# A change to a kernel

A Trainium2 kernel in Tile for eight cores. Each change is traced through the code before it is run; then its result is given, and at the end why.

## The inputs

From the reference program:

~~~python
D_MODEL = 1024
BATCH = 1
SEQ = 256
DEPTH = 1
CHUNK = 64
Q_BLOCK = 128
RET_HEADS = 4
RET_HEAD_DIM = 128
RET_WIDTH = RET_HEADS * RET_HEAD_DIM
FOX_HEADS = 8
FOX_HEAD_DIM = 64
FOX_WIDTH = FOX_HEADS * FOX_HEAD_DIM
MIX_WIDTH = RET_WIDTH + FOX_WIDTH
IN_PROJ_WIDTH = 4 * RET_WIDTH + 3 * FOX_WIDTH + FOX_HEADS
ROPE_BASE = 10000.0
N_EXPERTS = 32
TOP_K = 4
D_FF = D_MODEL
SWIGLU_ALPHA = 1.702
SWIGLU_LIMIT = 7.0
EXPERT_BLOCK = 256
RMS_EPS = 1e-5
GN_EPS = 1e-5
kernel_name = "hybrid_retention_fox_moe_block"
_drawn_inputs = setup_float32
def setup_float32(seed: int = 0) -> dict:
    key = jax.random.key(0)
    ks = jax.random.split(key, 14)
    f32 = jnp.float32
    x = jax.random.normal(ks[0], (BATCH, SEQ, D_MODEL), f32)
    norm_mix_g = 1.0 + 0.02 * jax.random.normal(ks[1], (DEPTH, D_MODEL), f32)
    w_in = jax.random.normal(ks[2], (DEPTH, D_MODEL, IN_PROJ_WIDTH), f32) * D_MODEL ** -0.5
    b_forget = jax.random.uniform(ks[3], (DEPTH, FOX_HEADS), f32, minval=1.0, maxval=6.0)
    w_out = jax.random.normal(ks[4], (DEPTH, MIX_WIDTH, D_MODEL), f32) * MIX_WIDTH ** -0.5
    norm_ffn_g = 1.0 + 0.02 * jax.random.normal(ks[5], (DEPTH, D_MODEL), f32)
    w_router = jax.random.normal(ks[6], (DEPTH, D_MODEL, N_EXPERTS), f32) * D_MODEL ** -0.5
    b_router = 0.01 * jax.random.normal(ks[7], (DEPTH, N_EXPERTS), f32)
    w_exp_in = jax.random.normal(ks[8], (DEPTH, N_EXPERTS, D_MODEL, 2 * D_FF), f32) * D_MODEL ** -0.5
    b_exp_in = 0.01 * jax.random.normal(ks[9], (DEPTH, N_EXPERTS, 2 * D_FF), f32)
    w_exp_out = jax.random.normal(ks[10], (DEPTH, N_EXPERTS, D_FF, D_MODEL), f32) * D_FF ** -0.5
    b_exp_out = 0.01 * jax.random.normal(ks[11], (DEPTH, N_EXPERTS, D_MODEL), f32)
    norm_final_g = 1.0 + 0.02 * jax.random.normal(ks[12], (D_MODEL,), f32)
    return {"x": x, "norm_mix_g": norm_mix_g, "w_in": w_in, "b_forget": b_forget,
            "w_out": w_out, "norm_ffn_g": norm_ffn_g, "w_router": w_router,
            "b_router": b_router, "w_exp_in": w_exp_in, "b_exp_in": b_exp_in,
            "w_exp_out": w_exp_out, "b_exp_out": b_exp_out, "norm_final_g": norm_final_g}
def setup_float32(seed=0):
    import zlib
    import numpy as np
    out = dict(_drawn_inputs(seed))
    spreads = {}
    factors = {'b_exp_in': 8.0, 'b_exp_out': 8.0, 'norm_final_g': 2.886}
    for name, (base, spread) in spreads.items():
        noise = np.random.default_rng([zlib.crc32(name.encode()), seed]).standard_normal(out[name].shape)
        drawn = base * np.exp(spread * noise) if base else spread * noise
        out[name] = __import__('jax').numpy.asarray(drawn.astype(out[name].dtype))
    for name, factor in factors.items():
        out[name] = (out[name] * factor).astype(out[name].dtype)
    return out
def setup_inputs():
    return {k: jnp.asarray(v).astype(jnp.bfloat16) for k, v in setup_float32(0).items()}
~~~

## The kernel

This version passes the check below.

~~~python
import numpy as np
import concourse.bass as bass
from concourse import mybir
F32 = mybir.dt.float32
F16 = mybir.dt.float16
BF = mybir.dt.bfloat16
A = mybir.AluOpType
AF = mybir.ActivationFunctionType
AX = mybir.AxisListType
E8 = ("core_a", "core_b", "hbm")
CAP = 64
def input_shard_spec():
    return {
        "w_out": (None, None, E8),
        "w_router": (None, E8, None),
        "w_exp_in": (None, E8, None, None),
        "b_exp_in": (None, E8, None),
        "w_exp_out": (None, E8, None, None),
        "b_exp_out": (None, E8, None),
    }
def _consts():
    S = 256
    half = 64
    inv = 10000.0 ** (-np.arange(half, dtype=np.float32) / np.float32(half))
    ang = np.arange(S, dtype=np.float32)[:, None] * inv[None, :].astype(np.float32)
    cos, sin = np.cos(ang).T, np.sin(ang).T
    cos2 = np.concatenate([cos, cos], 0)
    sin2 = np.concatenate([-sin, sin], 0)
    cs = np.concatenate([cos2, sin2], 1)[0:64].astype(np.float16)
    return cs
def kernel(tc, ins, outs):
    nc = tc.nc
    G = [list(range(8))]
    cs_np = _consts()
    cs_d = nc.inline_tensor(cs_np, name="csc")
    x_d, out_d = ins["x"], outs[0]
    pid_sp = nc.sync.partition_id()
    pid_v = nc.vector.partition_id()
    with (
        tc.sbuf_pool(name="keep", bufs=1) as kp,
        tc.sbuf_pool(name="wts", bufs=1) as wp,
        tc.sbuf_pool(name="wk", bufs=2) as wk,
        tc.psum_pool(name="psA", bufs=3) as psA,
        tc.psum_pool(name="psY", bufs=1) as psY,
        tc.psum_pool(name="psC", bufs=4) as psC,
        nc.allow_non_contiguous_dma(reason="small"),
        nc.allow_low_precision(reason="fp16 intermediates"),
    ):
        cnt = [0]
        fr_guard = tc.sbuf_pool(name="front", bufs=1)
        fr = fr_guard.__enter__()
        cur = [fr]
        def T(shape, dt, name, pool=None):
            return (pool or cur[0]).tile(shape, dt, name=name)
        def K(shape, dt, name):
            return kp.tile(shape, dt, name=name)
        def PA(shape, dt=F32):
            cnt[0] += 1
            return psA.tile(shape, dt, name=f"pa{cnt[0]}", tag="A")
        def PC(shape, dt=F32):
            cnt[0] += 1
            return psC.tile(shape, dt, name=f"pc{cnt[0]}", tag="C")
        def PY(shape, dt=F32):
            cnt[0] += 1
            return psY.tile(shape, dt, name=f"py{cnt[0]}", tag="Y")
        identb = K([128, 128], BF, "identb")
        nc.gpsimd.memset(identb[:], 1.0)
        nc.gpsimd.affine_select(identb[:], identb[:], pattern=[[-1, 128]], compare_op=A.is_equal, fill=0.0, base=0, channel_multiplier=1)
        ident = K([128, 128], F16, "ident")
        nc.gpsimd.tensor_copy(ident[:], identb[:])
        ident32 = K([128, 128], F32, "ident32")
        nc.gpsimd.tensor_copy(ident32[:], identb[:])
        nhalf = K([128, 2], F32, "nhalf")
        nc.gpsimd.memset(nhalf[:], -0.5)
        ones32 = T([128, 256], F32, "ones32")
        nc.gpsimd.memset(ones32[:], 1.0)
        perm = T([128, 128], F16, "perm")
        nc.gpsimd.tensor_copy(perm[:, 0:64], identb[:, 64:128])
        nc.gpsimd.tensor_copy(perm[:, 64:128], identb[:, 0:64])
        mneg = T([128, 128], BF, "mneg")
        nc.gpsimd.memset(mneg[:], 0.0)
        nc.gpsimd.affine_select(mneg[:], mneg[:], pattern=[[-1, 128]], compare_op=A.is_ge, fill=-1e30, base=0, channel_multiplier=1)
        ones16 = K([128, 128], F16, "ones16")
        nc.gpsimd.memset(ones16[:], 1.0)
        tri = K([128, 128], F16, "tri")
        nc.gpsimd.memset(tri[:], 1.0)
        nc.gpsimd.affine_select(tri[:], tri[:], pattern=[[1, 128]], compare_op=A.is_ge, fill=0.0, base=0, channel_multiplier=-1)
        trio = T([128, 256], F32, "trio")
        nc.gpsimd.memset(trio[:], 1.0)
        nc.gpsimd.tensor_copy(trio[:, 0:128], tri[:])
        iota = K([128, CAP], F16, "iota")
        nc.gpsimd.iota(iota[:], [[1, CAP]], base=1, channel_multiplier=0, allow_small_or_imprecise_dtypes=True)
        bsum = K([128, 4, 32], F32, "bsum")
        nc.gpsimd.tensor_tensor(bsum[:, 0], ident32[:, 0:32], ident32[:, 32:64], A.add)
        for j in range(2, 4):
            nc.gpsimd.tensor_tensor(bsum[:, 0], bsum[:, 0], ident32[:, 32 * j : 32 * j + 32], A.add)
        for j in range(1, 4):
            nc.gpsimd.tensor_copy(bsum[:, j], bsum[:, 0])
        sel1 = K([128, 4, 64], BF, "sel1")
        nc.gpsimd.memset(sel1[:], 1.0)
        nc.gpsimd.affine_select(sel1[:], sel1[:], pattern=[[-1, 4], [0, 64]], compare_op=A.is_equal, fill=0.0, base=0, channel_multiplier=1)
        sel2 = K([128, 4, 64], BF, "sel2")
        nc.gpsimd.memset(sel2[:], 2.0)
        nc.gpsimd.affine_select(sel2[:], sel2[:], pattern=[[-1, 4], [0, 64]], compare_op=A.is_equal, fill=0.0, base=0, channel_multiplier=1)
        b1 = K([128, 2048], BF, "b1")
        b2 = K([128, 1024], BF, "b2")
        nc.vector.memset(b1[:], 0.0)
        nc.vector.memset(b2[:], 0.0)
        order = tc.manual_schedule(engines={mybir.EngineType.SP})
        order.__enter__()
        xs = T([128, 2, 1024], BF, "xs")
        nc.sync.dma_start(out=xs[:, 0], in_=x_d[0, 0:128, :])
        nc.sync.dma_start(out=xs[:, 1], in_=x_d[0, 128:256, :])
        g8 = T([16, 128], BF, "g8")
        nc.sync.dma_start(out=g8[0:8], in_=ins["norm_mix_g"][0].rearrange("(k p) -> k p", p=128))
        nc.sync.dma_start(out=g8[8:16], in_=ins["norm_ffn_g"][0].rearrange("(k p) -> k p", p=128))
        w1v = [ins["w_exp_in"][0, e].rearrange("(k p) f -> p k f", p=128) for e in range(4)]
        w2v = [ins["w_exp_out"][0, e].rearrange("(k p) f -> p k f", p=128) for e in range(4)]
        wl = []
        W1 = {}
        W2 = {}
        def wload(src, shape, nm, last=False):
            t = wp.tile(shape, BF, name=nm, tag="w", bufs=27)
            m = shape[1] // 2
            for a, b in ((0, 4), (4, 6), (6, 8)) if last else ((0, m), (m, 2 * m)):
                i = nc.sync.dma_start(out=t[:, a:b], in_=src[:, a:b])
                if len(wl) >= 5:
                    tc.add_manual_dep(
                        i.ins, wl[-5].ins.name,
                        mybir.DependencyInfo(mybir.DependencyClass.Sync, mybir.DependencyReason.DATA),
                        reason="throttle",
                    )
                wl.append(i)
            return t
        def load1(e):
            for i in range(4):
                for gl in range(2):
                    if (e, i, gl) not in W1:
                        c0 = gl * 1024 + i * 256
                        W1[e, i, gl] = wload(w1v[e][:, :, c0 : c0 + 256], [128, 8, 256], f"w1_{e}_{i}_{gl}", (e, gl) in ((1, 0), (2, 0)) and i < 3)
        def load2(e):
            for i in range(4):
                if e < 3:
                    W2[e, i] = wload(w2v[e][:, 2 * i : 2 * i + 2, :], [128, 2, 1024], f"w2_{e}_{i}")
                else:
                    W2[e, i] = wload(w2v[e][:, :, 256 * i : 256 * i + 256], [128, 8, 256], f"w2_{e}_{i}", i == 3)
        W1[0, 0, 0] = wload(w1v[0][:, :, 0:256], [128, 8, 256], "w1_0_0_0")
        cst = T([128, 512], F16, "cst")
        nc.sync.dma_start(out=cst[0:64], in_=cs_d[:, :])
        W1[0, 0, 1] = wload(w1v[0][:, :, 1024:1280], [128, 8, 256], "w1_0_0_1")
        wi = ins["w_in"][0].rearrange("(k p) f -> p k f", p=128)
        wA = T([128, 8, 512], BF, "wA")
        ty = (pid_sp % 7) * 512
        for q in range(4):
            nc.sync.dma_start(out=wA[:, 2 * q : 2 * q + 2, :], in_=wi[:, 2 * q : 2 * q + 2, bass.ds(ty, 512)])
        wz = T([128, 8], BF, "wz")
        nc.sync.dma_start(out=wz[:], in_=ins["w_in"][0, bass.ds(pid_sp * 128, 128), 3584:3592])
        bfz = T([1, 8], BF, "bfz")
        nc.sync.dma_start(out=bfz[:], in_=ins["b_forget"][0:1, :])
        W1[0, 1, 0] = wload(w1v[0][:, :, 256:512], [128, 8, 256], "w1_0_1_0")
        wr = T([128, 32], BF, "wr")
        nc.sync.dma_start(out=wr[:], in_=ins["w_router"][0])
        load1(0)
        wo_r = T([128, 4, 128], BF, "wo_r")
        nc.sync.dma_start(out=wo_r[:], in_=ins["w_out"][0, 0:512, :].rearrange("(h p) c -> p h c", p=128))
        wo_f = T([64, 8, 128], BF, "wo_f")
        nc.sync.dma_start(out=wo_f[:], in_=ins["w_out"][0, 512:1024, :].rearrange("(h p) c -> p h c", p=64))
        br = K([16, 32], BF, "br")
        nc.sync.dma_start(out=br[:], in_=ins["b_router"][0:1, :].to_broadcast([16, 32]))
        load2(0)
        nc.sync.dma_start(out=b1[0:4], in_=ins["b_exp_in"][0])
        nc.sync.dma_start(out=b2[0:4], in_=ins["b_exp_out"][0])
        load1(1)
        load2(1)
        load1(2)
        load2(2)
        load1(3)
        load2(3)
        gfin = K([96, 256], BF, "gfin")
        gfin3 = K([32, 256], BF, "gfin3")
        gf = ins["norm_final_g"][:].unsqueeze(0)
        for j in range(4):
            nc.sync.dma_start(out=gfin[32 * j : 32 * j + 32] if j < 3 else gfin3[:], in_=gf[:, j * 256 : j * 256 + 256].to_broadcast([32, 256]))
        order.__exit__(None, None, None)
        cosk, sink = cst[:, 0:256], cst[:, 256:512]
        RP = K([128, 8, 258], F16, "RP")
        allfox = K([64, 8, 256], F16, "allfox")
        allret = K([128, 8, 128], F16, "allret")
        allh = K([128, 8, 2, 128], F16, "allh")
        alllg = K([16, 8, 66], F32, "alllg")
        gall = K([128, 66], F32, "gall")
        recv = [K([128, 2, n], F16, f"recv{d}") for d, n in enumerate((512, 256, 256))]
        finall_t = K([128, 8, 256], BF, "finall")
        finall = [finall_t[32 * d : 32 * d + 32] for d in range(4)]
        with tc.collective(
            replica_groups=G,
            shared_outs=[RP[:], allfox[:], allret[:], allh[:], alllg[:], gall[:], recv[0][:], recv[1][:], recv[2][:], finall_t[:]],
            sems=13,
        ) as cc:
            def send(dst, src, i, **kw):
                inc = cc.remote_dma_broadcast_einops(dst, src, remote_sem=cc.sems[i], **kw)
                return lambda: cc.wait_inc(cc.sems[i], inc, acquire=[dst])
            def bcast(dst, src, i, **kw):
                send(dst, src, i, **kw)()
            def rsq(out, in_):
                n = in_.shape[-1]
                nc.gpsimd.tensor_scalar(out[:], in_, 1e-5, None, A.add)
                nc.gpsimd.tensor_tensor(out[:], out[:], nhalf[:, 0:n], A.pow)
            front_order = tc.manual_schedule(engines={mybir.EngineType.PE, mybir.EngineType.DVE, mybir.EngineType.Activation, mybir.EngineType.Pool})
            front_order.__enter__()
            p = PY([128, 128])
            for _ in range(14):
                nc.tensor.matmul(p[:], lhsT=identb[:], rhs=identb[:], start=True, stop=True)
            ss = T([128, 2], F32, "ss")
            junk = K([128, 1024], BF, "junk")
            for tt in range(2):
                nc.scalar.activation(junk[:], xs[:, tt], AF.Square, scale=1.0 / 32, accum_out=ss[:, tt : tt + 1])
            r1 = T([128, 2], F32, "r1")
            rsq(r1, ss[:])
            pts = [PA([128, 4, 256], BF) for _ in range(2)]
            g16 = PA([128, 16], BF)
            gT = K([128, 16], F32, "gT")
            uT = T([128, 8, 256], F16, "uT")
            rbc = T([128, 2, 128], F32, "rbc")
            rB = T([128, 256], F32, "rB")
            def tr(k2, tt):
                for k in range(4):
                    kk = k2 * 4 + k
                    nc.tensor.transpose(pts[k2][:, k, tt * 128 : tt * 128 + 128], xs[:, tt, kk * 128 : kk * 128 + 128], identb[:])
            tr(0, 0)
            nc.tensor.transpose(g16[:], g8[:], identb[0:16, 0:16])
            tr(1, 0)
            tr(0, 1)
            tr(1, 1)
            nc.vector.tensor_copy(gT[:], g16[:])
            for k in range(8):
                if k in (1, 4, 6):
                    nc.scalar.activation(uT[:, k], pts[k // 4][:, k % 4], AF.Copy, scale=gT[:, k : k + 1])
                else:
                    nc.vector.tensor_scalar(uT[:, k], pts[k // 4][:, k % 4], gT[:, k : k + 1], None, A.mult)
            uTo = T([128, 256], F16, "uTo")
            nc.vector.tensor_copy(uTo[:].unsqueeze(1), uT[:, bass.ds(pid_v, 1)])
            for tt in range(2):
                nc.vector.tensor_scalar(rbc[:, tt], ones32[:, 0:128], r1[:, tt : tt + 1], None, A.mult)
            pj = [PC([128, 256]) for _ in range(4)]
            for k in range(8):
                if k == 6:
                    p = PA([128, 256])
                    for tt in range(2):
                        nc.tensor.matmul(p[:, tt * 128 : tt * 128 + 128], lhsT=rbc[:, tt], rhs=ident32[:], start=True, stop=True)
                    nc.vector.tensor_copy(rB[:], p[:])
                if k == 7:
                    pz = PY([128, 2, 8])
                    for tt in range(2):
                        nc.tensor.matmul(pz[:, tt], lhsT=uTo[:, tt * 128 : tt * 128 + 128], rhs=wz[:], start=True, stop=True)
                for j in (3, 0, 1, 2):
                    nc.tensor.matmul(pj[j][:], lhsT=wA[:, k, j * 128 : j * 128 + 128], rhs=uT[:, k], start=(k == 0), stop=(k == 7))
            P16 = T([128, 8, 258], F16, "P16")
            pj3 = T([128, 256], F32, "pj3")
            for tt in range(2):
                nc.vector.tensor_scalar(P16[:, :, 256 + tt], pz[:, tt], r1[:, tt : tt + 1], None, A.mult)
            nc.scalar.copy(pj3[:], pj[3][:])
            nc.gpsimd.tensor_tensor(P16[:, 6, 0:256], pj3[:], rB[:], A.mult)
            nc.gpsimd.tensor_copy(cst[64:128, 0:256], cst[0:64, 0:256])
            nc.gpsimd.tensor_scalar(cst[64:128, 256:512], cst[0:64, 256:512], -1.0, None, A.mult)
            for j in range(3):
                nc.vector.tensor_tensor(P16[:, 2 * j, 0:256], pj[j][:], rB[:], A.mult)
                (nc.scalar.copy if j < 2 else nc.vector.tensor_copy)(P16[:, 2 * j + 1, 0:256], P16[:, 2 * j, 0:256])
            nc.vector.tensor_copy(P16[:, 7, 0:256], P16[:, 6, 0:256])
            wait_rp = send(RP[:], P16[:], 0, rearrange="R p S f -> S p R f")
            par = pid_v % 2
            dist = T([128, 3, 128], F32, "dist")
            nc.gpsimd.iota(dist[:, 0:2], [[-128, 2], [1, 128]], base=128, channel_multiplier=-1, allow_small_or_imprecise_dtypes=True)
            nc.vector.scalar_tensor_tensor(dist[:, 1], dist[:, 1], -1.0, dist[:, 1], A.mult, A.max)
            nc.vector.memset(dist[64:128, 1, 0:64], 1e9)
            nc.gpsimd.memset(dist[:, 2], 1e9)
            lgs = T([128, 8], F32, "lgs")
            for h in range(4):
                nc.gpsimd.memset(lgs[:, 2 * h : 2 * h + 2], float(np.log1p(-np.exp2(-5.0 - h))))
            cmt = T([128, 2], F32, "cmt")
            nc.gpsimd.memset(cmt[:], 0.0)
            nc.gpsimd.memset(cmt[0:64, 0:1], 0.125)
            nc.gpsimd.memset(cmt[64:128, 1:2], 0.125)
            slt = K([128, 2, 32], F16, "slt")
            nc.gpsimd.memset(slt[:], 0.0)
            for t in range(2):
                nc.gpsimd.tensor_tensor(slt[:, t, t:32:2], bsum[:, 0, 0:16], bsum[:, 0, 16:32], A.add)
            selt = [slt[:, t] for t in range(2)]
            zid = T([128, 3, 128], F16, "zid")
            nc.gpsimd.memset(zid[:], 0.0)
            nc.gpsimd.tensor_copy(zid[:, 1], ident[:])
            slc = K([128, 2, 32], F16, "slc")
            selc = [slc[:, t] for t in range(2)]
            lgc = T([128, 1], F32, "lgc")
            nc.vector.tensor_copy(lgc[:], lgs[:, bass.ds(pid_v, 1)])
            Wd = T([128, 3, 128], F16, "Wd")
            nc.scalar.activation(Wd[:], dist[:], AF.Exp, scale=lgc[:])
            pb = PY([128, 8])
            nc.tensor.matmul(pb[:], lhsT=ones16[0:1, :], rhs=bfz[:], start=True, stop=True)
            bf32 = T([128, 1], F32, "bf32")
            nc.vector.tensor_copy(bf32[:], pb[:, bass.ds(pid_v, 1)])
            cm32 = T([128, 1], F32, "cm32")
            nc.vector.tensor_copy(cm32[:], cmt[:, bass.ds(par, 1)])
            nc.vector.tensor_copy(slc[:], zid[:, bass.ds(1 - pid_v // 4, 2), bass.ds((pid_v % 4) * 32, 32)])
            co = T([128, 128], F16, "co")
            nc.vector.tensor_copy(co[:], cosk[:, bass.ds(par * 128, 128)])
            wrs = T([128, 32], F32, "wrs")
            gc32 = T([128, 1], F32, "gc32")
            nc.vector.tensor_copy(gc32[:], gT[:, bass.ds(pid_v + 8, 1)])
            nc.vector.tensor_scalar(wrs[:], wr[:], gc32[:], None, A.mult)
            wait_rp()
            front_order.__exit__(None, None, None)
            fqT = T([128, 256], F16, "fqT")
            nc.vector.tensor_scalar(fqT[:], RP[:, 4, 0:256], cm32[:], None, A.mult)
            zs = T([128, 2], F32, "zs")
            zt = T([128, 2], F32, "zt")
            nc.vector.reduce_sum(zs[:], RP[:, :, 256:258].rearrange("p r f -> p f r"), axis=AX.X)
            nc.vector.tensor_scalar(zs[:], zs[:], bf32[:], None, A.add)
            nc.scalar.activation(zt[:], zs[:], AF.Abs)
            nc.scalar.activation(zt[:], zt[:], AF.Exp, scale=-1.0)
            nc.scalar.activation(zt[:], zt[:], AF.Ln, bias=1.0)
            nc.vector.tensor_scalar(zs[:], zs[:], 0.0, None, A.min)
            nc.vector.tensor_tensor(zs[:], zt[:], zs[:], A.subtract)
            lfb = T([128, 2, 128], F32, "lfb")
            for tt in range(2):
                nc.vector.tensor_scalar(lfb[:, tt], ones32[:, 0:128], zs[:, tt : tt + 1], None, A.mult)
            sc_ = []
            for qt in range(2):
                nk = 128 * (qt + 1)
                ps_ = PC([128, 256])
                nc.tensor.matmul(ps_[:, 0:nk], lhsT=fqT[:, qt * 128 : qt * 128 + 128], rhs=RP[:, 5, 0:nk], start=True, stop=False, skip_group_check=True)
                nc.tensor.matmul(ps_[:, nk - 128 : nk], lhsT=identb[:], rhs=mneg[:], start=False, stop=False, skip_group_check=True)
                sc_.append(ps_)
            nc.tensor.matmul(sc_[0][:, 0:128], lhsT=lfb[:, 0], rhs=trio[:, 0:128], start=False, stop=True, skip_group_check=True)
            nc.tensor.matmul(sc_[1][:], lhsT=lfb[:, 0], rhs=trio[:], start=False, stop=False, skip_group_check=True)
            nc.tensor.matmul(sc_[1][:, 128:256], lhsT=lfb[:, 1], rhs=trio[:, 0:128], start=False, stop=True, skip_group_check=True)
            psw = PC([128, 2, 256])
            nc.tensor.matmul(psw[:, 0], lhsT=perm[:], rhs=RP[:, 1, 0:256], start=True, stop=True)
            nc.tensor.matmul(psw[:, 1], lhsT=perm[:], rhs=RP[:, 0, 0:256], start=True, stop=True)
            pv = PA([128, 4, 128], F16)
            for tt in range(2):
                nc.tensor.transpose(pv[:, tt], RP[:, 2, tt * 128 : tt * 128 + 128], ident[:])
                nc.tensor.transpose(pv[:, 2 + tt], RP[:, 6, tt * 128 : tt * 128 + 128], ident[:])
            v16 = T([128, 2, 128], F16, "v16")
            vf = T([128, 2, 64], F16, "vf")
            kT = T([128, 256], F16, "kT")
            qT = T([128, 128], F16, "qT")
            kt1 = T([128, 256], F32, "kt1")
            kt2 = T([128, 256], F32, "kt2")
            qt1 = T([128, 128], F32, "qt1")
            qt2 = T([128, 128], F32, "qt2")
            rqo = T([128, 128], F16, "rqo")
            rgo = T([128, 128], F16, "rgo")
            sgT = T([128, 128], F16, "sgT")
            gt = T([128, 128], F32, "gt")
            own = bass.ds(par * 128, 128)
            nc.vector.tensor_copy(rqo[:], RP[:, 0, own])
            nc.gpsimd.tensor_tensor(kt1[:], RP[:, 1, 0:256], cosk, A.mult)
            nc.gpsimd.tensor_tensor(qt1[:], rqo[:], co[:], A.mult)
            mxs = [wk.tile([128, 4], F32, name=f"mx{qt}", tag="mx") for qt in range(2)]
            pes = [wk.tile([128, 256], F32, name=f"pe{qt}", tag="pe") for qt in range(2)]
            for qt in range(2):
                nk = 128 * (qt + 1)
                nc.vector.reduce_max(mxs[qt][:, 0:1], sc_[qt][:, 0:nk], axis=AX.X, negate=True)
                nc.scalar.activation(pes[qt][:, 0:nk], sc_[qt][:, 0:nk], AF.Exp, bias=mxs[qt][:, 0:1], accum_out=mxs[qt][:, 1:2])
            nc.vector.tensor_tensor(kt2[:], psw[:, 0], sink, A.mult)
            nc.vector.tensor_tensor(kT[:], kt1[:], kt2[:], A.add)
            nc.vector.tensor_tensor(qt2[:], psw[:, 1, own], sink[:, own], A.mult)
            nc.vector.tensor_tensor(qT[:], qt1[:], qt2[:], A.add)
            pT = T([128, 3, 128], F16, "pT")
            for qt in range(2):
                nk = 128 * (qt + 1)
                mx, pe = mxs[qt], pes[qt]
                nc.vector.reciprocal(mx[:, 2:3], mx[:, 1:2])
                pn = wk.tile([128, 256], F16, name=f"pn{qt}", tag="pn")
                nc.vector.tensor_scalar(pn[:, 0:nk], pe[:, 0:nk], mx[:, 2:3], None, A.mult)
                pt_ = PA([128, 2, 128], F16)
                for kt in range(qt + 1):
                    nc.tensor.transpose(pt_[:, kt], pn[:, kt * 128 : kt * 128 + 128], ident[:])
                nc.scalar.copy(pT[:, qt : 2 * qt + 1], pt_[:, 0 : qt + 1])
            nc.scalar.copy(v16[:], pv[:, 0:2])
            nc.vector.tensor_copy(vf[:], pv[:, 2:4, bass.ds(par * 64, 64)])
            p = PC([128, 2, 128])
            for kt in range(2):
                nc.tensor.matmul(p[:, kt], lhsT=kT[:, kt * 128 : kt * 128 + 128], rhs=qT[:], start=True, stop=True)
            SM = T([128, 2, 128], F16, "SM")
            nc.vector.scalar_tensor_tensor(SM[:], p[:], 128 ** -0.5, Wd[:, bass.ds(1 - par, 2)], A.mult, A.mult)
            po = PC([64, 256])
            nc.tensor.matmul(po[:, 0:128], lhsT=vf[:, 0], rhs=pT[:, 0], start=True, stop=True)
            for kt in range(2):
                nc.tensor.matmul(po[:, 128:256], lhsT=vf[:, kt], rhs=pT[:, 1 + kt], start=(kt == 0), stop=(kt == 1))
            foxT = T([64, 256], F16, "foxT")
            nc.scalar.copy(foxT[:], po[:])
            wait_fox = send(allfox[:], foxT[:], 1, repeat="R p f -> S p R f")
            nc.vector.tensor_copy(rgo[:], RP[:, 3, own])
            nc.scalar.activation(gt[:], rgo[:], AF.Tanh, scale=0.5)
            nc.vector.scalar_tensor_tensor(sgT[:], gt[:], 1.0, rgo[:], A.add, A.mult)
            po = PA([128, 128])
            for kt in range(2):
                nc.tensor.matmul(po[:], lhsT=SM[:, kt], rhs=v16[:, kt], start=(kt == 0), stop=(kt == 1))
            st = T([128, 6], F32, "st")
            mv = T([128, 2], F32, "mv")
            nc.vector.bn_stats(st[:], po[:])
            nc.vector.bn_aggr(mv[:], st[:])
            rs = T([128, 1], F32, "rs")
            rsq(rs, mv[:, 1:2])
            on = T([128, 128], F16, "on")
            nc.vector.tensor_scalar(on[:], po[:], mv[:, 0:1], rs[:], A.subtract, A.mult)
            p = PA([128, 128], F16)
            nc.tensor.transpose(p[:], on[:], ident[:])
            retT = T([128, 128], F16, "retT")
            nc.vector.scalar_tensor_tensor(retT[:], p[:], 0.5, sgT[:], A.mult, A.mult)
            wait_ret = send(allret[:], retT[:], 2, repeat="R p f -> S p R f")
            wait_fox()
            wait_ret()
            hh = T([128, 2, 128], F32, "hh")
            h16 = T([128, 2, 128], F16, "h16")
            lg = T([128, 66], F32, "lg")
            phs = []
            for tt in range(2):
                p = PC([128, 128])
                for f in range(8):
                    nc.tensor.matmul(p[:], lhsT=allfox[:, f, tt * 128 : tt * 128 + 128], rhs=wo_f[:, f], start=(f == 0), stop=False)
                phs.append(p)
            for tt in range(2):
                p = phs[tt]
                for h in range(4):
                    nc.tensor.matmul(p[:], lhsT=allret[:, 2 * h + tt], rhs=wo_r[:, h], start=False, stop=(h == 3))
                nc.vector.tensor_tensor(hh[:, tt], p[:], xs[:, tt, bass.ds(pid_v * 128, 128)], A.add)
                nc.vector.tensor_copy(h16[:, tt], hh[:, tt])
                nc.scalar.activation(junk[:, 0:128], hh[:, tt], AF.Square, scale=1.0 / 32, accum_out=lg[:, 64 + tt : 65 + tt])
            p = PA([128, 2, 128])
            for tt in range(2):
                nc.tensor.transpose(p[:, tt], hh[:, tt], ident32[:])
            hT = T([128, 2, 128], F32, "hT")
            nc.vector.tensor_copy(hT[:], p[:])
            p = PA([128, 2, 32])
            for tt in range(2):
                nc.tensor.matmul(p[:, tt], lhsT=hT[:, tt], rhs=wrs[:], start=True, stop=True)
            nc.vector.tensor_copy(lg[:, 0:64], p[:].rearrange("p a b -> p (a b)"))
            wait_lg = send(alllg[:], lg[:], 3, rearrange="R (S a) f -> S a R f")
            wait_h = send(allh[:], h16[:], 4, repeat="R p t f -> S p R t f")
            wait_lg()
            fr_guard.__exit__(None, None, None)
            late_guard = tc.sbuf_pool(name="late", bufs=1, reuse_waits="tile")
            cur[0] = late_guard.__enter__()
            ls = T([16, 66], F32, "ls")
            nc.vector.reduce_sum(ls[:], alllg[:].rearrange("p r f -> p f r"), axis=AX.X)
            gm = T([16, 66], F32, "gm")
            r2o = gm[:, 64:66]
            nc.gpsimd.tensor_scalar(r2o, ls[:, 64:66], 1e-5, None, A.add)
            nc.gpsimd.tensor_tensor(r2o, r2o, nhalf[0:16], A.pow)
            lgt = T([16, 2, 32], F32, "lgt")
            t8 = T([16, 2, 8], F32, "t8")
            rep = T([16, 2, 32], F32, "rep")
            nm = T([16, 2], F32, "nm")
            ex = T([16, 2, 32], F32, "ex")
            mk = T([16, 2, 32], F32, "mk")
            gate = T([16, 2, 32], F32, "gate")
            gs = T([16, 2], F32, "gs")
            for tt in range(2):
                nc.vector.scalar_tensor_tensor(lgt[:, tt], ls[:, tt * 32 : tt * 32 + 32], r2o[:, tt : tt + 1], br[:], A.mult, A.add)
                nc.vector.max(t8[:, tt], lgt[:, tt])
            nc.vector.tensor_scalar(nm[:], t8[:, :, 0], -1.0, None, A.mult)
            nc.vector.memset(t8[:, :, 4:8], 3.0e38)
            for tt in range(2):
                nc.scalar.activation(ex[:, tt], lgt[:, tt], AF.Exp, bias=nm[:, tt : tt + 1])
                nc.vector.match_replace(rep[:, tt], t8[:, tt], lgt[:, tt], -3.0e38)
            nc.vector.tensor_tensor(mk[:], rep[:], lgt[:], A.not_equal)
            for tt in range(2):
                nc.vector.scalar_tensor_tensor(gate[:, tt], ex[:, tt], 1.0, mk[:, tt], A.mult, A.mult, accum_out=gs[:, tt : tt + 1])
            nc.vector.reciprocal(gs[:], gs[:])
            for tt in range(2):
                nc.vector.tensor_scalar(gm[:, tt * 32 : tt * 32 + 32], gate[:, tt], gs[:, tt : tt + 1], 0.5, A.mult, A.mult)
            bcast(gall[:], gm[:], 12, repeat="R a f -> S (R a) f")
            r2 = gall[:, 64:66]
            gl_ = T([128, 2, 4], F32, "gl")
            nc.vector.tensor_copy(gl_[:], gall[:, 0:64].rearrange("p (t e) -> p t e", t=2)[:, :, bass.ds(pid_v * 4, 4)])
            mkl = T([128, 2, 4], F16, "mkl")
            nc.vector.tensor_scalar(mkl[:], gl_[:], 0.0, None, A.is_gt)
            p = PA([128, 2, 4])
            nc.tensor.matmul(p[:, 0], lhsT=tri, rhs=mkl[:, 0], start=True, stop=True)
            nc.tensor.matmul(p[:, 1], lhsT=ones16[:], rhs=mkl[:, 0], start=True, stop=False)
            nc.tensor.matmul(p[:, 1], lhsT=tri, rhs=mkl[:, 1], start=False, stop=True)
            pos = T([128, 2, 4], F16, "pos")
            nc.vector.tensor_tensor(pos[:], p[:], mkl[:], A.mult)
            pn_ = PA([1, 4])
            for tt in range(2):
                nc.tensor.matmul(pn_[:], lhsT=ones16[:, 0:1], rhs=mkl[:, tt], start=(tt == 0), stop=(tt == 1))
            load = T([1, 1], F32, "load")
            loadi = T([1, 1], mybir.dt.int32, "loadi")
            nc.vector.reduce_max(load[:], pn_[:], axis=AX.X)
            nc.vector.tensor_copy(loadi[:], load[:])
            E01 = T([128, 2, 4, CAP], F16, "E01")
            PT = T([128, 2, 4, CAP], F16, "PT")
            for tt in range(2):
                nc.vector.tensor_tensor(
                    E01[:, tt], iota.unsqueeze(1).to_broadcast([128, 4, CAP]), pos[:, tt].unsqueeze(2).to_broadcast([128, 4, CAP]), A.is_equal)
                nc.vector.tensor_scalar(PT[:, tt], E01[:, tt], r2[:, tt : tt + 1], None, A.mult)
            wait_h()
            xg = T([128, 8, 256], F16, "xg")
            for k in range(8):
                p = PC([128, 256])
                for tt in range(2):
                    nc.tensor.matmul(p[:], lhsT=allh[:, k, tt], rhs=PT[:, tt].rearrange("p e s -> p (e s)"), start=(tt == 0), stop=(tt == 1))
                if k % 2 == 0:
                    nc.vector.tensor_scalar(xg[:, k], p[:], gT[:, 8 + k : 9 + k], None, A.mult)
                else:
                    nc.scalar.activation(xg[:, k], p[:], AF.Copy, scale=gT[:, 8 + k : 9 + k])
            P2 = T([128, 4, 256], F16, "P2")
            Gms = [wk.tile([128, 2, 2, CAP], F16, name=f"Gm{e}", tag="Gm") for e in range(4)]
            def build_P2(e):
                Gm = Gms[e]
                for tt in range(2):
                    nc.scalar.activation(Gm[:, tt], E01[:, tt, e].unsqueeze(1).to_broadcast([128, 2, CAP]), AF.Copy, scale=gl_[:, tt, e : e + 1])
                p = PA([128, 256], F16)
                for tt in range(2):
                    nc.tensor.transpose(p[:, tt * 128 : tt * 128 + 128], Gm[:, tt].rearrange("p d s -> p (d s)"), ident[:])
                nc.scalar.copy(P2[:, e], p[:])
            pout = [[PC([128, 512]) for _ in range(2)] for _ in range(2)]
            aTs = [wk.tile([128, 8, CAP], F16, name=f"aT{e}", tag="aT") for e in range(4)]
            def layer1(s1, i, w, xe, aT, fill=False):
                ph = PA([128, 2, 2, CAP])
                if fill:
                    for _ in range(4):
                        nc.tensor.matmul(ph[:].rearrange("p a b c -> p (a b c)"), lhsT=ident[:], rhs=xg[:, 0], start=True, stop=True)
                for gl in range(2):
                    for j in range(2):
                        o = ph[:, gl, j]
                        c0 = gl * 1024 + i * 256 + j * 128
                        nc.tensor.matmul(o, lhsT=b1[:, c0 : c0 + 128], rhs=s1, start=True, stop=False)
                        for k in range(8):
                            nc.tensor.matmul(o, lhsT=w[gl][:, k, j * 128 : j * 128 + 128], rhs=xe[:, k], start=False, stop=(k == 7))
                g_ = wk.tile([128, 2, CAP], F32, name=f"g{cnt[0]}", tag="g")
                s_ = wk.tile([128, 2, CAP], F32, name=f"s{cnt[0]}", tag="s")
                l_ = wk.tile([128, 2, CAP], F32, name=f"l{cnt[0]}", tag="l")
                nc.vector.tensor_scalar(g_[:], ph[:, 0], 7.0, None, A.min)
                nc.scalar.activation(s_[:], g_[:], AF.Tanh, scale=0.851)
                nc.vector.tensor_scalar(l_[:], ph[:, 1], 7.0, -7.0, A.min, A.max)
                nc.vector.scalar_tensor_tensor(l_[:], l_[:], 1.0, g_[:], A.add, A.mult)
                nc.vector.scalar_tensor_tensor(aT[:, 2 * i : 2 * i + 2], s_[:], 1.0, l_[:], A.add, A.mult)
            def cblk(w, dh):
                w = w.rearrange("p (j c) -> p j c", c=256)
                return w[:, 1:3] if dh else w[:, 0:4:3]
            def layer2(py, s2, w, aT, q):
                for f in range(2):
                    for dh in range(2):
                        nc.tensor.matmul(py[64 * dh : 64 * dh + 64, :], lhsT=aT[:, 2 * q + f], rhs=cblk(w[:, f], dh), start=(q == 0 and f == 0), stop=False, skip_group_check=True)
                if q == 3:
                    for dh in range(2):
                        nc.tensor.matmul(py[64 * dh : 64 * dh + 64, :], lhsT=s2, rhs=cblk(b2[:], dh), start=False, stop=True, skip_group_check=True)
            def evac(py):
                cnt[0] += 1
                y16 = wk.tile([128, 512], F16, name=f"y{cnt[0]}", tag="y")
                nc.scalar.copy(y16[:], py[:])
                return y16
            def scatter(y16, p2, first):
                for tt in range(2):
                    for dh in range(2):
                        nc.tensor.matmul(pout[tt][dh][:], lhsT=p2[64 * dh : 64 * dh + 64, tt:256:2], rhs=y16[64 * dh : 64 * dh + 64, :], start=first, stop=False, skip_group_check=True)
            nload = nc.values_load(loadi[:], min_val=0, max_val=256)
            def overflow_step(ov, e):
                def O(shape, dt, name, bufs=1):
                    return ov.tile(shape, dt, name="o_" + name, tag=name, bufs=bufs)
                pe_, ge_ = O([128, 2], F32, "pe"), O([128, 2], F32, "ge")
                s1, s2 = O([128, 1, 64], BF, "s1"), O([128, 1, 64], BF, "s2")
                nc.vector.tensor_copy(pe_[:].unsqueeze(2), pos[:, :, bass.ds(e, 1)])
                nc.vector.tensor_copy(ge_[:].unsqueeze(2), gl_[:, :, bass.ds(e, 1)])
                nc.vector.tensor_copy(s1[:], sel1[:, bass.ds(e, 1)])
                nc.vector.tensor_copy(s2[:], sel2[:, bass.ds(e, 1)])
                o01, opt, ogm = O([128, 2, CAP], F16, "o01"), O([128, 2, CAP], F16, "opt"), O([128, 2, 2, CAP], F16, "ogm")
                for tt in range(2):
                    nc.vector.tensor_scalar(o01[:, tt], iota[:], pe_[:, tt : tt + 1], None, A.is_equal)
                    nc.vector.tensor_scalar(opt[:, tt], o01[:, tt], r2[:, tt : tt + 1], None, A.mult)
                    nc.vector.tensor_scalar(ogm[:, tt], o01[:, tt].unsqueeze(1).to_broadcast([128, 2, CAP]), ge_[:, tt : tt + 1], None, A.mult)
                p = PA([128, 8, CAP])
                for k in range(8):
                    for tt in range(2):
                        nc.tensor.matmul(p[:, k], lhsT=allh[:, k, tt], rhs=opt[:, tt], start=(tt == 0), stop=(tt == 1))
                oxg = O([128, 8, CAP], F16, "oxg")
                nc.vector.tensor_tensor(oxg[:], p[:], gT[:, 8:16].unsqueeze(2).to_broadcast([128, 8, CAP]), A.mult)
                op2 = O([128, 256], F16, "op2")
                p = PY([128, 256], F16)
                for tt in range(2):
                    nc.tensor.transpose(p[:, tt * 128 : tt * 128 + 128], ogm[:, tt].rearrange("p d s -> p (d s)"), ident[:])
                nc.scalar.copy(op2[:], p[:])
                oaT = O([128, 8, CAP], F16, "oaT")
                w1e = ins["w_exp_in"][0, bass.ds(e, 1)].rearrange("o (k p) f -> p (o k) f", p=128)
                w2e = ins["w_exp_out"][0, bass.ds(e, 1)].rearrange("o (k p) f -> p (o k) f", p=128)
                for h in range(2):
                    phs = []
                    for gl in range(2):
                        w = O([128, 8, 512], BF, "ow", 1)
                        c0 = gl * 1024 + h * 512
                        nc.gpsimd.dma_start(out=w[:], in_=w1e[:, :, c0 : c0 + 512])
                        ph = PA([64, 512])
                        nc.tensor.matmul(ph[:], lhsT=s1[:, 0], rhs=b1[:, c0 : c0 + 512], start=True, stop=False)
                        for k in range(8):
                            nc.tensor.matmul(ph[:], lhsT=oxg[:, k], rhs=w[:, k], start=False, stop=(k == 7))
                        phs.append(ph)
                    og, os_, ol = (O([64, 512], F32, n) for n in ("og", "os", "ol"))
                    oa = O([64, 512], F16, "oa")
                    nc.vector.tensor_scalar(og[:], phs[0][:], 7.0, None, A.min)
                    nc.scalar.activation(os_[:], og[:], AF.Tanh, scale=0.851)
                    nc.vector.tensor_scalar(ol[:], phs[1][:], 7.0, -7.0, A.min, A.max)
                    nc.vector.scalar_tensor_tensor(ol[:], ol[:], 1.0, og[:], A.add, A.mult)
                    nc.vector.scalar_tensor_tensor(oa[:], os_[:], 1.0, ol[:], A.add, A.mult)
                    p = PA([128, 4, CAP], F16)
                    for j in range(4):
                        nc.tensor.transpose(p[:, j], oa[:, j * 128 : j * 128 + 128], ident[0:64, 0:64])
                    nc.vector.tensor_copy(oaT[:, 4 * h : 4 * h + 4], p[:])
                py = PY([128, 512])
                for q in range(4):
                    w = O([128, 2, 1024], BF, "ow2", 1)
                    nc.gpsimd.dma_start(out=w[:], in_=w2e[:, 2 * q : 2 * q + 2, :])
                    layer2(py, s2[:, 0], w, oaT, q)
                scatter(evac(py), op2[:], False)
            def overflow():
                with tc.If(nload > 64, preferred_fallthrough_block=True):
                    with tc.sbuf_pool(name="ovf", bufs=1) as ov:
                        with tc.For_i(0, 4 - CAP // 64, 1):
                            nc.vector.tensor_scalar(pos[:], pos[:], float(CAP), None, A.subtract)
                            with tc.For_i(0, 4, 1) as e:
                                overflow_step(ov, e)
            for e in range(3):
                aT = aTs[e]
                for i in range(4):
                    layer1(sel1[:, e], i, [W1[e, i, gl] for gl in range(2)], xg[:, :, e * CAP : e * CAP + CAP], aT)
                    if i == 0 and e > 0:
                        scatter(y16, P2[:, e - 1], e == 1)
                build_P2(e)
                py = PY([128, 512])
                for q in range(4):
                    layer2(py, sel2[:, e], W2[e, q], aT, q)
                y16 = evac(py)
            overflow()
            build_P2(3)
            eps = T([128, 1], F32, "eps")
            nc.vector.memset(eps[:], 1e-5)
            tail_order = tc.manual_schedule(engines={mybir.EngineType.PE, mybir.EngineType.DVE, mybir.EngineType.Activation})
            tail_order.__enter__()
            aT = aTs[3]
            for i in range(4):
                layer1(sel1[:, 3], i, [W1[3, i, gl] for gl in range(2)], xg[:, :, 3 * CAP : 4 * CAP], aT, i > 1)
                if i == 0:
                    scatter(y16, P2[:, 2], False)
            warm2 = T([128, 1], F32, "warm2")
            nc.scalar.activation(warm2[:], eps[:], AF.Sqrt)
            pf = PY([96, 256])
            for j in range(3):
                for tt in range(2):
                    nc.tensor.matmul(pf[32 * j : 32 * j + 32, :], lhsT=selc[tt], rhs=allh[:, 2 * j : 2 * j + 2, tt, :], start=(tt == 0), stop=False, skip_group_check=True)
            part = [T([128, 2, 512], F16, "part0"), T([128, 2, 256], F16, "part1"), T([128, 2, 256], F16, "part2")]
            waits = []
            pys, y3s = {}, {}
            def l2(j, fts, first, last):
                if first:
                    pys[j] = PA([128, 256])
                    nc.tensor.matmul(pys[j][0:64, :], lhsT=sel2[:, 3], rhs=b2[:, j * 256 : j * 256 + 256], start=True, stop=False, skip_group_check=True)
                py = pys[j]
                n = len(fts) // 2
                for q in range(n):
                    for hf in range(2):
                        ft = fts[n * hf + q]
                        nc.tensor.matmul(py[64 * hf : 64 * hf + 64, :], lhsT=aT[:, ft], rhs=W2[3, j][:, ft, :], start=(hf == 1 and first and q == 0), stop=(last and q == n - 1), skip_group_check=True)
                if last:
                    y3s[j] = wk.tile([128, 256], F16, name=f"y3{j}", tag="y3")
                    (nc.scalar.copy if j == 3 else nc.vector.tensor_copy)(y3s[j][:], py[:])
            def sc2(j):
                dh, cj = ((0, 0), (1, 0), (1, 1), (0, 1))[j]
                for tt in range(2):
                    nc.tensor.matmul(pout[tt][dh][:, cj * 256 : cj * 256 + 256], lhsT=P2[:, 3, tt:256:2], rhs=y3s[j][:], start=False, stop=True, skip_group_check=True)
            def flush(j):
                dh, cj = ((0, 0), (1, 0), (1, 1), (0, 1))[j]
                cs = slice(cj * 256, cj * 256 + 256)
                pi = (0, 0, 1, 2)[j]
                ps = slice(256, 512) if j == 1 else slice(0, 256)
                nc.vector.tensor_copy(part[pi][:, 0, ps], pout[0][dh][:, cs])
                (nc.vector.tensor_copy if j == 2 else nc.scalar.copy)(part[pi][:, 1, ps], pout[1][dh][:, cs])
                if j > 0:
                    waits.append(send(recv[pi][:], part[pi][:], 5 + pi, rearrange="R (S a) t f -> S (R a) t f"))
            aS = T([64, 2, 128], F16, "aS")
            aTok = T([128, 2, 2, 128], F16, "aTok")
            lo, hi = (0, 1, 2, 3), (4, 5, 6, 7)
            l2(0, lo, True, False)
            l2(0, hi, False, True)
            p = PA([64, 2, 128], F16)
            for q in range(2):
                nc.tensor.transpose(p[:, q], aT[:, 6 + q], ident[:])
            nc.scalar.copy(aS[:], p[:])
            l2(1, lo, True, False)
            sc2(0)
            l2(1, hi, False, True)
            flush(0)
            p = PA([128, 2, 2, 128])
            for q in range(2):
                nc.tensor.matmul(p[:, q], lhsT=aS[:, q], rhs=P2[0:64, 3].rearrange("s (p t) -> s t p", t=2), start=True, stop=True)
            nc.scalar.copy(aTok[:], p[:])
            l2(2, lo, True, False)
            sc2(1)
            flush(1)
            l2(2, hi, False, True)
            l2(3, lo, True, False)
            sc2(2)
            l2(3, (4, 5), False, True)
            flush(2)
            for q in range(2):
                for tt in range(2):
                    nc.tensor.matmul(pout[tt][0][:, 256:512], lhsT=aTok[:, q, tt], rhs=W2[3, 3][:, 6 + q, :], start=False, stop=False, skip_group_check=True)
            sc2(3)
            flush(3)
            pf3 = PA([32, 256])
            for tt in range(2):
                nc.tensor.matmul(pf3[:], lhsT=selc[tt], rhs=allh[:, 6:8, tt, :], start=(tt == 0), stop=False, skip_group_check=True)
            jf = T([96, 256], F32, "jf")
            jg = T([32, 256], F32, "jg")
            sf = T([96, 1], F32, "sf")
            sg = T([32, 2], F32, "sg")
            pg = T([96, 256], F32, "pg")
            pg3 = T([32, 256], F32, "pg3")
            def take(o, pi, q):
                for tt in range(2):
                    nc.tensor.matmul(o, lhsT=selt[tt], rhs=recv[pi][:, tt, q * 256 : q * 256 + 256], start=False, stop=(tt == 1), skip_group_check=True)
            waits[0]()
            take(pf[0:32, :], 0, 0)
            take(pf[32:64, :], 0, 1)
            waits[1]()
            take(pf[64:96, :], 1, 0)
            nc.scalar.activation(jf[:], pf[:], AF.Square, scale=1.0 / 32, accum_out=sf[:])
            nc.vector.tensor_tensor(pg[:], pf[:], gfin[0:96], A.mult)
            waits[2]()
            take(pf3[:], 2, 0)
            ps = PA([32, 1])
            nc.tensor.matmul(ps[:], lhsT=bsum[0:96, 0], rhs=sf[:], start=True, stop=True)
            nc.vector.tensor_scalar(sg[:, 1:2], ps[:], 1e-5, None, A.add)
            nc.scalar.activation(jg[:], pf3[:], AF.Square, scale=1.0 / 32, accum_out=sg[:, 0:1])
            rm = T([32, 1], F32, "rm")
            nc.scalar.activation(rm[:], sg[:, 0:1], AF.Sqrt, bias=sg[:, 1:2])
            nc.vector.tensor_tensor(pg3[:], pf3[:], gfin3[:], A.mult)
            rf = T([96, 1], F32, "rf")
            nc.vector.reciprocal(rf[0:32], rm[:])
            fin = T([96, 256], BF, "fin")
            fin3 = T([32, 256], BF, "fin3")
            nc.vector.tensor_scalar(fin3[:], pg3[:], rf[0:32], None, A.mult)
            for q in (1, 2):
                nc.scalar.copy(rf[32 * q : 32 * q + 32], rf[0:32])
            nc.vector.tensor_scalar(fin[:], pg[:], rf[:], None, A.mult)
            tail_order.__exit__(None, None, None)
            ws = [send(finall[d], fin[32 * d : 32 * d + 32] if d < 3 else fin3[:], 8 + d, repeat="R p f -> S p R f") for d in (3, 0, 1, 2)]
            for w in ws:
                w()
        ov = out_d[0].rearrange("(r m) (j c) -> j m r c", r=8, c=256)
        for j in (3, 0, 1, 2):
            nc.sync.dma_start(out=ov[j], in_=finall[j])
        late_guard.__exit__(None, None, None)
~~~

## The check

Each version is built for the chip and then run in the instruction-level simulator with its race detector on. The run must end, and the outputs must be finite and agree with the reference within bounds. A version can fail by a data race, a semaphore race, a deadlock, NaN or inf, wrong values, a read of memory that it has not written, or a refusal by the build. The simulator fills memory that was never written with NaN and refuses most reads of bytes that still belong to an earlier tile. Tile gives a tile its slot at its first write; tiles of one tag take their slots in the order in which the code first writes them, while other ready work may be reordered; a deadlock over slots is found when the kernel is built. The race detector takes semaphore waits and drains, with what follows from them, as order. Queue order serves between TensorE's matmuls and transposes, except in the row-tile case below; on another engine it does not order a compute instruction's write after an earlier compute instruction's read, whatever the distance. It also counts as data races, when nothing orders them, two engines on one PSUM bank and 32-partition quadrant, reads included; two matmuls from different row tiles of one tiling mode into one bank and quadrant; and two Pool instructions in which different Q7 cores both read or both write the same 16 partitions, the cores being counted from each operand's start partition. A wait on an engine's compute instruction covers its earlier compute instructions. Most reads of SBUF or PSUM bytes last written under another tensor's name are refused, padding included.

## Change 1, to the kernel above

~~~diff
--- before.py
+++ after.py
@@ -190,11 +190,14 @@
         alllg = K([16, 8, 66], F32, "alllg")
         gall = K([128, 66], F32, "gall")
         recv = [K([128, 2, n], F16, f"recv{d}") for d, n in enumerate((512, 256, 256))]
+        part2 = K([128, 2, 256], F16, "part2")
+        red3 = K([32, 256], F16, "red3")
         finall_t = K([128, 8, 256], BF, "finall")
         finall = [finall_t[32 * d : 32 * d + 32] for d in range(4)]
         with tc.collective(
             replica_groups=G,
-            shared_outs=[RP[:], allfox[:], allret[:], allh[:], alllg[:], gall[:], recv[0][:], recv[1][:], recv[2][:], finall_t[:]],
+            shared_ins=[part2[:]],
+            shared_outs=[RP[:], allfox[:], allret[:], allh[:], alllg[:], gall[:], recv[0][:], recv[1][:], recv[2][:], red3[:], finall_t[:]],
             sems=13,
         ) as cc:
             def send(dst, src, i, **kw):
@@ -650,7 +653,7 @@
             for j in range(3):
                 for tt in range(2):
                     nc.tensor.matmul(pf[32 * j : 32 * j + 32, :], lhsT=selc[tt], rhs=allh[:, 2 * j : 2 * j + 2, tt, :], start=(tt == 0), stop=False, skip_group_check=True)
-            part = [T([128, 2, 512], F16, "part0"), T([128, 2, 256], F16, "part1"), T([128, 2, 256], F16, "part2")]
+            part = [T([128, 2, 512], F16, "part0"), T([128, 2, 256], F16, "part1"), part2]
             waits = []
             pys, y3s = {}, {}
             def l2(j, fts, first, last):
@@ -678,7 +681,7 @@
                 nc.vector.tensor_copy(part[pi][:, 0, ps], pout[0][dh][:, cs])
                 (nc.vector.tensor_copy if j == 2 else nc.scalar.copy)(part[pi][:, 1, ps], pout[1][dh][:, cs])
                 if j > 0:
-                    waits.append(send(recv[pi][:], part[pi][:], 5 + pi, rearrange="R (S a) t f -> S (R a) t f"))
+                    waits.append(send(red3[:], part[pi][:], 5 + pi, reduce="R (S a) t f -> S (t a) f", op=A.add) if j == 3 else send(recv[pi][:], part[pi][:], 5 + pi, rearrange="R (S a) t f -> S (R a) t f"))
             aS = T([64, 2, 128], F16, "aS")
             aTok = T([128, 2, 2, 128], F16, "aTok")
             lo, hi = (0, 1, 2, 3), (4, 5, 6, 7)
@@ -729,7 +732,7 @@
             nc.scalar.activation(jf[:], pf[:], AF.Square, scale=1.0 / 32, accum_out=sf[:])
             nc.vector.tensor_tensor(pg[:], pf[:], gfin[0:96], A.mult)
             waits[2]()
-            take(pf3[:], 2, 0)
+            nc.tensor.matmul(pf3[:], lhsT=ident[0:32, 0:32], rhs=red3[:], start=False, stop=True, skip_group_check=True)
             ps = PA([32, 1])
             nc.tensor.matmul(ps[:], lhsT=bsum[0:96, 0], rhs=sf[:], start=True, stop=True)
             nc.vector.tensor_scalar(sg[:, 1:2], ps[:], 1e-5, None, A.add)
~~~

### Trace

1. Hunks in order.
 - Hunk 1: new keep tiles `part2` [128, 2, 256] F16 (1024 bytes per partition) and `red3` [32, 256] F16 (512 bytes). `shared_ins=[part2[:]]` is added and `red3[:]` joins `shared_outs`; `sems=13` is unchanged.
 - Hunk 2: `part[2]` becomes the keep tile instead of a late tile.
 - Hunk 3: for j == 3 the send goes to `red3` on semaphore 5 + 2 = 7, with `reduce="R (S a) t f -> S (t a) f", op=A.add`.
 - Hunk 4: `take(pf3[:], 2, 0)` (two matmuls with `selt`) becomes one matmul with `ident[0:32, 0:32]` and `red3`.

2. Space: keep grows by 1536 bytes and late loses 1024. The growth is small, so no total is formed. The old late tile named "part2" is gone, so the name is used once.

3. Who writes `part2` before the send? `flush(3)` has pi = 2, ps = 0:256. It writes `part[pi][:, 0, ps]` by VectorE and `part[pi][:, 1, ps]` by `nc.scalar.copy`. Both t planes are full 128 x 256, so all of `part2` is written before the send, which Tile orders after both writes as a read of that tile.

4. Semaphores: `waits` gets j=1 (semaphore 5), j=2 (semaphore 6), j=3 (semaphore 7). `waits[2]()` is therefore the reduce's wait, and its closure holds `acquire=[dst]` with dst `red3[:]`. Later sends use 8 to 11 and `gall` uses 12, so 7 is not shared. How the builder lowers `reduce`, and whether it initialises `red3`, is not in the printed lines. The Trainium skill's DMA page warns that accumulating DMAs on the same bytes lose additions unless each waits for the earlier one; whether this helper meets that cannot be settled here.

5. New matmul operands: `ident[0:32, 0:32]` is F16 [32, 32] in SBUF and `red3` F16 [32, 256], both from partition 0; output `pf3` is [32, 256] F32, 1 KiB of one bank. Its group was opened by the `selc` matmul at tt=0 with start=True. The new matmul has start=False, so it accumulates, and stop=True ends the group. Legal, and the later reads of `pf3` follow it.

6. Does the new row order agree with the rows of `pf3`? First, which token lies on a row of `part2`. `P2[:, 3]` has columns tt*128 + p, hence the token index 0..255. `sc2` uses `lhsT=P2[:, 3, tt:256:2]`, so partition p of `pout[tt]` is token 2p + tt. The `aTok` path agrees, with `"s (p t) -> s t p"`. `flush` copies `pout[t]` into plane t. So `part2[16S + a, t]` holds token 32S + 2a + t.

7. Rows of `pf3` by the first group: `slc` takes columns `(pid_v % 4) * 32` of the identity plane. On core 0, `bass.ds(1, 2)` gives tt=0 the identity and tt=1 zeros, so row m is token m. On core 5 the start is 0: tt=0 is zeros, tt=1 is the identity from column 32, so row m is token 128 + 32 + m = 160 + m = 32*5 + m. Rows are in token order.

8. The removed take: `slt[:, t, t:32:2]` receives the sum of two 16-column slices of `bsum`, which is 1 where p mod 16 equals the column. So `selt[t]` sends partition 16R + a to row 2a + t, summing over R. That is order (a t), matching step 7.

9. The new destination is `"S (t a) f"`: row 16t + a, and the identity matmul leaves it there. On core 0:
 - t=0, a=0: row 0 holds token 0, correct.
 - t=0, a=1: row 1 holds token 2; `pf3` row 1 is token 1.
 - t=1, a=0: row 16 holds token 1; `pf3` row 16 is token 16.
 - t=1, a=15: row 31 holds token 31, correct.
 Equality 16t + a = 2a + t requires a = 15t, so only rows 0 and 31 agree. Thirty of 32 rows add another token's expert sum to the residual.

10. Does a later line undo it? `pg3` and `fin3` are row-wise, `rf[0:32]` likewise, and `ov` is `"(r m) (j c) -> j m r c"` with m the token within a core's 32. Nothing permutes rows. The `sg[:, 0:1]` sum also mixes in the wrong rows, so the norm of all four column blocks is shifted for those tokens. Columns 768 to 1023 are wrong directly: `b_exp_out` is scaled by 8, and the expert sums differ between tokens, so the error is not near rounding.

11. Forecast: wrong values should come first, and on every schedule, provided the reduce builds and lands whole. The unprinted lowering of `reduce` leaves a smaller chance of a refusal or of a race on accumulation; no printed line shows either. The mismatch of (t a) with the (a t) rows of `selc` decides the verdict.

Verdict before the run: it gives wrong values (chance of passing: 3 in 100).

### Result

The version failed with a data race.

~~~text
concourse.bass_interp.WorkerRaceCondition: Worker process crashed during simulation: 1 (exit code 1), 2 (exit code 1), 3 (exit code 1), 4 (exit code 1), 5 (exit code 1), 6 (exit code 1), 7 (exit code 1), 8 (exit code 1)
Worker 1 raised bass_rust.RaceCondition: Multi-core race on part2_361: prior op issued by core 0, current op issued by core 6 (detected on core 0)
READ(part2_361) without proper synchronization with prior op WRITE(part2_361) which is core 0 Activation instruction #65, but this READ is only synchronized with core 0 Activation instructions through #23.
Prior Instruction I-1904 : ACT TensorCopy wait:S[PE_88]>=939 out=[dt.float16@part2_361_set+256:[[512, 128], [1, 256]]] in=[dt.float32@pc38_782_set+256:[[512, 128], [1, 256]]]  update:S[Activation_88]++1 layer=timed_kernel
Current Instruction I-1905 :  PL RemoteDMABroadcastHostgenTriggerAnt wait:S[Activation_88]>=69 out=[dt.float16@red3_362_set:[[256, 32], [1, 256]]] in=[dt.float16@part2_361_set:[[512, 128], [1, 512]]] contiguous_bytes=512 remote_sem=108 remote_sem_name=collective_7_88 local_sem_update=SyncUpdate(sync_type='semaphore', id=127, ant_name='DMAHOSTGEN1_88', update_mode='sem-add-imm', update_value=16, update_reg=None) src_stride_d=4194304 src_stride_i=262144 src_stride_j=512 dst_stride_s=0 dst_stride_i=262144 dst_stride_j=4194304 dim_i=16 dim_j=2 dst_shared=False cce=1 cce_dtype=7 replica_group_size= [cut]
Prior Instruction Traceback:
File "kernel.py", line 714, in kernel
flush(3)
File "kernel.py", line 682, in flush
(nc.vector.tensor_copy if j == 2 else nc.scalar.copy)(part[pi][:, 1, ps], pout[1][dh][:, cs])
Current Instruction Traceback:
File "kernel.py", line 714, in kernel
flush(3)
~~~

## Trying a fix

The message says that core 6's reduce, I-1905, reads core 0's `part2_361` although it is ordered behind core 0's Activation instructions only through #23; I-1904, the `flush(3)` copy into plane t=1, is #65. The wait `Activation_88>=69` on I-1905 concerns core 6's own copy. With `reduce=` each receiver pulls from all eight `part2` tiles, whereas the old `rearrange=` pushed its own finished source. Hunk 3 set this off; `waits[2]()` comes after the pull. A repair needs an arrival from every core, sent after both copies and waited for before any pull. Pushing `part2[0:16]`, which both copies wrote, into the now idle `recv[2]` supplies it. A fresh semaphore avoids mixing counts. Step 9's row slip is still there, so the destination becomes `(a t)`.

~~~diff
--- before.py
+++ after.py
@@ -199,5 +199,5 @@
             shared_ins=[part2[:]],
             shared_outs=[RP[:], allfox[:], allret[:], allh[:], alllg[:], gall[:], recv[0][:], recv[1][:], recv[2][:], red3[:], finall_t[:]],
-            sems=13,
+            sems=14,
         ) as cc:
             def send(dst, src, i, **kw):
@@ -681,6 +681,9 @@
                 nc.vector.tensor_copy(part[pi][:, 0, ps], pout[0][dh][:, cs])
                 (nc.vector.tensor_copy if j == 2 else nc.scalar.copy)(part[pi][:, 1, ps], pout[1][dh][:, cs])
+                if j == 3:
+                    ready = cc.remote_dma_broadcast_einops(recv[2][:], part2[0:16], remote_sem=cc.sems[13], repeat="R a t f -> S (R a) t f")
+                    cc.wait_inc(cc.sems[13], ready, acquire=[recv[2][:], part2[:]], block_collective=True)
                 if j > 0:
-                    waits.append(send(red3[:], part[pi][:], 5 + pi, reduce="R (S a) t f -> S (t a) f", op=A.add) if j == 3 else send(recv[pi][:], part[pi][:], 5 + pi, rearrange="R (S a) t f -> S (R a) t f"))
+                    waits.append(send(red3[:], part[pi][:], 5 + pi, reduce="R (S a) t f -> S (a t) f", op=A.add) if j == 3 else send(recv[pi][:], part[pi][:], 5 + pi, rearrange="R (S a) t f -> S (R a) t f"))
             aS = T([64, 2, 128], F16, "aS")
             aTok = T([128, 2, 2, 128], F16, "aTok")
~~~

Each ready push waits for both local copies, and the Pool wait for all 16 increments holds the reduce, so every peer's `part2` is complete before a pull. Row 2a + t then matches `selc`. No tile is added, only one semaphore. The risks are a refusal of the `(a t)` pattern or of the blocking wait by an unprinted check, and fp16 rounding in the reduction. These leave a pass more likely than not. Chance of passing: 70 in 100.

The patched version passed the check.

The pass confirms the order before the pull, and the outputs agree with the reference under the `(a t)` rows; the patched version was not run on a chip. It cures the race and keeps the reduce. Each core's pull now waits for all eight cores' arrivals, as a read of all eight sources has to. By default `cc.wait_inc` executes nothing and makes this core's later accesses to the buffers in `acquire` wait; with `block_collective=True` it runs as a Pool wait and holds the later sends, the reduce among them. No run tested `(a t)`, the `acquire` list or `block_collective=True` alone, so whether `part2[:]` in `acquire` would have been enough is not shown.

## Why change 1 failed

The deciding rule is that a broadcast with `reduce=` reads the peers' sources, so each source has to be filled, and that known to the receiver, before the pull. Before the change `rearrange=` pushed: each sender read its own `part[2]` behind its own engine waits, and the receiver's count of 16 stood before `take(pf3[:], 2, 0)`. The count on the reduce's `remote_sem` is of all eight cores' reads of this core's source, 64 in all, and protects only a later rewrite of that source.

The second rule is that the rows added into `pf3` have to be in the order of `selc`. `selt` used to give it; with an identity matmul the destination pattern has to be `(a t)`.

On a chip the race is harm and not only a checker's objection, because nothing orders the remote read after the write. The Trainium skill's architecture page says that engines synchronise only through semaphores and that unsynchronised concurrent access to one memory is a real hazard. The stale sum itself was not run.

The trace in hindsight. Step 3 fell short: "all of `part2` is written before the send, which Tile orders after both writes" holds for a core's own `part2`, but the step took it as enough, as if the transfer were a push like the neighbouring sends, and did not ask about the peers' tiles. The change itself hinted otherwise: `shared_ins=[part2[:]]` declares the source shared, and none of the pushes declares its source.

Step 4 is right that `waits[2]()` is the reduce's wait and acquires `red3[:]`, but it did not ask what the count means. Its worry about accumulation concerned the destination, while the race is on the source. Step 11 therefore ranked a race as a side chance and expected wrong values first on every schedule; the race stopped the simulation instead.

Steps 6 to 9 hold. The printed `dst_stride_j=4194304` is 16 times `dst_stride_i=262144`, with `dim_i=16`, which confirms row 16t + a. The wrong values were not run, because the race came first. The patched version changes the destination to `(a t)` and passes, as the arithmetic of those steps asks.

To carry over. When a push with `rearrange=` becomes a broadcast with `reduce=`, find what makes each receiver wait until every peer has written its source; a wait on the receiver's own engines, or the count of reads on `remote_sem`, does not do it.
